# A change to a kernel

A Trainium2 kernel in Tile. Each change is traced through the code before it is run; then its result is given, and at the end why.

## The inputs

From the reference program:

~~~python
D_MODEL = 1024
BATCH = 1
SEQ = 512
DEPTH = 1
CHUNK = 64
HEAD_DIM = 64
N_HEADS_A = 8
N_HEADS_B = 8
WIDTH_A = N_HEADS_A * HEAD_DIM
WIDTH_B = N_HEADS_B * HEAD_DIM
LEFT_CHUNKS = 8
BAND = (LEFT_CHUNKS + 1) * CHUNK
MAX_REL = 128
N_REL = 2 * MAX_REL + 1
SB_BLOCK = 128
N_EXPERTS = 16
N_GROUPS = 4
EXPERTS_PER_GROUP = N_EXPERTS // N_GROUPS
TOP_K = 2
D_EXPERT = 512
ALPHA = (2 * DEPTH) ** 0.25
BETA_INIT = (8 * DEPTH) ** -0.25
LN_EPS = 1e-5
SPLIT_A = 3 * WIDTH_A
SPLIT_B = SPLIT_A + 3 * WIDTH_B
PROJ_COLS = SPLIT_B + 2 * D_MODEL
kernel_name = "hybrid_chunked_relpos_stickbreaking_grouped_moe_deepnorm"
_drawn_inputs = setup_inputs
def setup_inputs(seed: int = 0) -> dict:
    key = jax.random.key(seed)
    ks = jax.random.split(key, 16)
    f32 = jnp.float32
    col_scale = np.ones((PROJ_COLS,), np.float32)
    col_scale[2 * WIDTH_A:3 * WIDTH_A] = BETA_INIT
    col_scale[SPLIT_A + 2 * WIDTH_B:SPLIT_B] = BETA_INIT
    x = jax.random.normal(ks[0], (BATCH, SEQ, D_MODEL), f32)
    w_in = jax.random.normal(ks[1], (DEPTH, D_MODEL, PROJ_COLS), f32) * D_MODEL ** -0.5 * jnp.asarray(col_scale)
    rel_bias = jax.random.normal(ks[2], (DEPTH, N_HEADS_A, N_REL), f32) * 0.1
    w_up_a = jax.random.normal(ks[3], (DEPTH, WIDTH_A, D_MODEL), f32) * WIDTH_A ** -0.5 * BETA_INIT
    w_up_b = jax.random.normal(ks[4], (DEPTH, WIDTH_B, D_MODEL), f32) * WIDTH_B ** -0.5 * BETA_INIT
    w_out = jax.random.normal(ks[5], (DEPTH, D_MODEL, D_MODEL), f32) * D_MODEL ** -0.5 * BETA_INIT
    ln1_g = 1.0 + 0.02 * jax.random.normal(ks[6], (DEPTH, D_MODEL), f32)
    ln1_b = 0.02 * jax.random.normal(ks[7], (DEPTH, D_MODEL), f32)
    w_router = jax.random.normal(ks[8], (D_MODEL, N_EXPERTS), f32) * D_MODEL ** -0.5
    b_router = 0.01 * jax.random.normal(ks[9], (N_EXPERTS,), f32)
    w_gate = jax.random.normal(ks[10], (DEPTH, N_EXPERTS, D_MODEL, D_EXPERT), f32) * D_MODEL ** -0.5 * BETA_INIT
    w_up = jax.random.normal(ks[11], (DEPTH, N_EXPERTS, D_MODEL, D_EXPERT), f32) * D_MODEL ** -0.5 * BETA_INIT
    w_down = jax.random.normal(ks[12], (DEPTH, N_EXPERTS, D_EXPERT, D_MODEL), f32) * D_EXPERT ** -0.5 * BETA_INIT
    ln2_g = 1.0 + 0.02 * jax.random.normal(ks[13], (DEPTH, D_MODEL), f32)
    ln2_b = 0.02 * jax.random.normal(ks[14], (DEPTH, D_MODEL), f32)
    return {"x": x, "w_in": w_in, "rel_bias": rel_bias, "w_up_a": w_up_a, "w_up_b": w_up_b,
            "w_out": w_out, "ln1_g": ln1_g, "ln1_b": ln1_b, "w_router": w_router,
            "b_router": b_router, "w_gate": w_gate, "w_up": w_up, "w_down": w_down,
            "ln2_g": ln2_g, "ln2_b": ln2_b}
def setup_inputs(seed=0):
    import zlib
    import numpy as np
    out = dict(_drawn_inputs(seed))
    spreads = {}
    factors = {'rel_bias': 8.0, 'w_up_a': 4.006, 'b_router': 16.346, 'ln2_g': 7.529, 'ln2_b': 7.885}
    for name, (base, spread) in spreads.items():
        noise = np.random.default_rng([zlib.crc32(name.encode()), seed]).standard_normal(out[name].shape)
        drawn = base * np.exp(spread * noise) if base else spread * noise
        out[name] = __import__('jax').numpy.asarray(drawn.astype(out[name].dtype))
    for name, factor in factors.items():
        out[name] = (out[name] * factor).astype(out[name].dtype)
    return out
~~~

## The kernel

This version passes the check below. Parts that the changes do not touch are left out, as marked.

~~~python
from contextlib import ExitStack
import concourse.bass as bass
import concourse.tile as tile
from concourse import mybir
from concourse._compat import with_exitstack
F32 = mybir.dt.float32
F32R = mybir.dt.float32r
BF = mybir.dt.bfloat16
I32 = mybir.dt.int32
AF = mybir.ActivationFunctionType
OP = mybir.AluOpType
AX = mybir.AxisListType
P = 128
S = 512
D = 1024
KT = D // P
NT = S // P
HD = 64
NE = 16
DE = 512
CAP = 128
ALPHA = 2.0 ** 0.25
EPS = 1e-5
SCALE = HD ** -0.5
NEG = -1.0e30
BIG = 16384
TINY = 2.0 ** -126
NG = 8
NRAW = 23
NRAW3 = 11
AHEAD = 4
GATHERS = ((2, 1),), ((2, 1),), (), ((1, 0), (2, 1))
RAW1 = 2
EARLY = 2
RING = 4
NXG = 2
LASTP = 180
WARM = 8
WARM2 = 8
WARM3 = 4
WARM4 = 2
NWO1 = 2
@with_exitstack
def kernel_body(ctx: ExitStack, tc: tile.TileContext, xT, x, wq, wv, relr, wupa, wupb, wout,
                      ln1g, ln1b, wrt, brt, gbc, wg, wu, wd, ln2g, ln2b, out):
    nc = tc.nc
    PSUM = bass.MemoryType.PSUM
    def sb(name, bufs=1, side="left"):
        return tc.tile_pool(name=name, bufs=bufs, side=side, reuse_waits="tile")
    def ps(name):
        return tc.tile_pool(name=name, bufs=1, space=PSUM, reuse_waits="tile")
    const = ctx.enter_context(sb("const"))
    ring = ctx.enter_context(sb("ring"))
    dram = ctx.enter_context(tc.tile_pool(name="dram", bufs=1, space=bass.MemoryType.DRAM))
    ctx.enter_context(nc.allow_non_contiguous_dma(reason="row layouts"))
    x1d = dram.tile([S, D], F32, name="x1d")
    x1k = dram.tile([S, D], F32, name="x1k")
    jp = const.tile([P, P], I32, name="jp")
    nc.gpsimd.iota(jp, pattern=[[1, P]], base=0, channel_multiplier=-1)
    ident = const.tile([P, P], F32, name="ident")
    nc.vector.tensor_scalar(ident, jp, 0.0, None, op0=OP.is_equal)
    identb = const.tile([P, P], BF, name="identb")
    nc.vector.tensor_scalar(identb, jp, 0.0, None, op0=OP.is_equal)
    sbmask = const.tile([P, P], BF, name="sbmask")
    nc.vector.tensor_scalar(sbmask, jp, 0.0, NEG, op0=OP.is_ge, op1=OP.mult)
    tri = const.tile([P, P], BF, name="tri")
    nc.vector.tensor_scalar(tri, jp, 0.0, None, op0=OP.is_gt)
    mhalf = const.tile([P, 1], F32, name="mhalf")
    nc.gpsimd.memset(mhalf, -0.5)
    ones = const.tile([P, P], BF, name="ones")
    nc.gpsimd.memset(ones, 1.0)
    onesf = const.tile([P, P], F32, name="onesf")
    nc.gpsimd.memset(onesf, 1.0)
    slots = const.tile([P, P], F32, name="slots")
    nc.gpsimd.iota(slots, pattern=[[1, P]], base=1, channel_multiplier=0,
                   allow_small_or_imprecise_dtypes=True)
    off4 = const.tile([P, NT], F32, name="off4")
    nc.gpsimd.iota(off4, pattern=[[-P, NT]], base=1, channel_multiplier=0,
                   allow_small_or_imprecise_dtypes=True)
    c4 = const.tile([P, 4], F32, name="c4")
    nc.gpsimd.iota(c4, pattern=[[-1, 4]], base=4, channel_multiplier=0, allow_small_or_imprecise_dtypes=True)
    tie = const.tile([P, 4, 4], F32, name="tie")
    nc.gpsimd.iota(tie, pattern=[[-1, 4], [1, 4]], base=0, channel_multiplier=0, allow_small_or_imprecise_dtypes=True)
    nc.vector.tensor_scalar(tie, tie, 0.0, -TINY, op0=OP.is_lt, op1=OP.mult)
    tokf = const.tile([P, NT, NE], F32, name="tokf")
    nc.gpsimd.iota(tokf, pattern=[[P, NT], [0, NE]], base=BIG, channel_multiplier=1,
                   allow_small_or_imprecise_dtypes=True)
    part = const.tile([P, 1], BF, name="part")
    nc.gpsimd.iota(part, pattern=[[0, 1]], base=0, channel_multiplier=1, allow_small_or_imprecise_dtypes=True)
    aux = const.tile([P, NT], BF, name="aux")
    nc.gpsimd.iota(aux, pattern=[[P, NT]], base=-BIG, channel_multiplier=0,
                   allow_small_or_imprecise_dtypes=True)
    ordered, pe_order = [False], [False]
    def ko(ins):
        pe = pe_order[0] and ins.ins.engine == mybir.EngineType.PE
        return tc.keep_in_program_order(ins) if ordered[0] or pe else ins
    def split_hi(raw, eng="a"):
        hi = ring.tile([P, 1024], F32R, name="whi", bufs=RING)
        lo = ring.tile([P, 1024], F32R, name="wlo", bufs=RING)
        if eng == "a":
            ko(nc.scalar.activation(hi, raw, AF.Copy))
        else:
            ko(nc.vector.tensor_copy(hi, raw))
        return raw, hi, lo
    def split_lo(raw, hi, lo, eng="v"):
        e = nc.vector if eng == "v" else nc.gpsimd
        ko(e.tensor_tensor(lo, raw, hi.bitcast(F32), op=OP.subtract))
        return hi, lo
    def split(raw, eng="a", leng="v"):
        return split_lo(*split_hi(raw, eng), leng)
    def split_w(src):
        raw = raw1.tile([P, 1024], F32, name="raw", bufs=RAW1)
        nc.sync.dma_start(raw, src)
        return split(raw)
    def busy(o, n):
        for _ in range(n):
            ko(nc.tensor.matmul(o.rearrange("p (k f) -> p k f", k=4), ones, ones[:, None, :].to_broadcast([P, 4, P]),
                                start=True, stop=True))
    def mm3(o, ahi, alo, bhi, blo, start, stop):
        ko(nc.tensor.matmul(o, ahi, bhi, start=start, stop=False))
        ko(nc.tensor.matmul(o, ahi, blo, start=False, stop=False))
        ko(nc.tensor.matmul(o, alo, bhi, start=False, stop=stop))
    e_r1 = ExitStack()
    raw1 = e_r1.enter_context(sb("raw1", side="right"))
    e_o = ExitStack()
    opool = e_o.enter_context(sb("o", side="right"))
    e_x = ExitStack()
    xpool = e_x.enter_context(sb("xt", side="right"))
    e_g = ExitStack()
    gpool = e_g.enter_context(sb("gates", side="right"))
    e_at = ExitStack()
    at = e_at.enter_context(sb("at", side="right"))
    aps = e_at.enter_context(ps("aps"))
    xhi = xpool.tile([P, KT, S], F32R, name="xhi")
    xlo = xpool.tile([P, KT, S], F32R, name="xlo")
    VT = []
    OH = [opool.tile([P, 4, S], F32R, name=f"ohi{b}") for b in range(2)]
    OL = [opool.tile([P, 4, S], F32R, name=f"olo{b}") for b in range(2)]
    def load_x(c, first):
        raw = at.tile([P, 1024], F32, name="xr", bufs=2)
        if c == 0:
            w = raw1.tile([P, 1024], F32, name="raw", bufs=RAW1)
            hi = ring.tile([P, 1024], F32R, name="whi", bufs=RING)
            lo = ring.tile([P, 1024], F32R, name="wlo", bufs=RING)
            parts = [slice(0, 512), slice(512, 1024)]
        else:
            parts = [slice(0, 1024)]
        for k, cs in enumerate(parts):
            n = 2 // len(parts)
            nc.sync.dma_start(raw[:, cs].rearrange("p (k t) -> p k t", k=n),
                              xT[(2 * c + k) * P:(2 * c + k + n) * P].rearrange("(k p) t -> p k t", p=P))
            if c == 0:
                nc.scalar.dma_start(w[:, cs], first[:, cs])
        for k in range(2):
            cs = slice(k * 512, (k + 1) * 512)
            nc.scalar.activation(xhi[:, 2 * c + k], raw[:, cs], AF.Copy)
            nc.vector.tensor_tensor(xlo[:, 2 * c + k], raw[:, cs], xhi[:, 2 * c + k].bitcast(F32), op=OP.subtract)
            if c == 0:
                nc.scalar.activation(hi[:, cs], w[:, cs], AF.Copy)
                nc.vector.tensor_tensor(lo[:, cs], w[:, cs], hi[:, cs].bitcast(F32), op=OP.subtract)
        return (hi, lo) if c == 0 else None
    def values(b):
        VT.append(at.tile([P, NT, 512], F32, name=f"v{b}"))
        acc = [aps.tile([P, 512], F32, name="s" if i < 2 else "tp", bufs=2) for i in range(NT)]
        for c in range(4):
            w = load_x(c, wv[b, c]) if b == 0 else None
            hi, lo = w or split_w(wv[b, c])
            for k in range(2):
                for i in range(NT):
                    kt = 2 * c + k
                    ts = slice(i * P, (i + 1) * P)
                    mm3(acc[i], xhi[:, kt, ts], xlo[:, kt, ts], hi[:, k * 512:(k + 1) * 512],
                        lo[:, k * 512:(k + 1) * 512], kt == 0, kt == KT - 1)
        for i in range(NT):
            nc.scalar.activation(VT[b][:, i], acc[i], AF.Copy)
    def project(col, done, psum=None):
        st = {}
        def step(kt):
            if kt == 0:
                st["w"] = split_w(wq[col])
                st["o"] = psum() if psum else aps.tile([P, S], F32, name="pj", bufs=3)
            hi, lo = st["w"]
            cs = slice(kt * P, (kt + 1) * P)
            mm3(st["o"], hi[:, cs], lo[:, cs], xhi[:, kt], xlo[:, kt], kt == 0, kt == KT - 1)
            if kt == KT - 1:
                done(st["o"])
        return [lambda kt=kt: step(kt) for kt in range(KT)]
    def qk_proj(b, pr):
        heads = [[], []]
        sgn = -SCALE if b == 0 else SCALE
        def q_done(pq):
            for h in range(2):
                hs = slice(h * HD, (h + 1) * HD)
                q = at.tile([P, S], F32R, name="q", bufs=4)
                nc.scalar.activation(q[0:HD], pq[hs], AF.Copy, scale=sgn)
                nc.vector.scalar_tensor_tensor(q[HD:P], pq[hs], sgn, q[0:HD].bitcast(F32),
                                               op0=OP.mult, op1=OP.subtract)
                heads[h].append(q)
        def k_done(pk):
            for h in range(2):
                hs = slice(h * HD, (h + 1) * HD)
                k1 = at.tile([P, S], F32R, name="k1", bufs=4)
                k2 = at.tile([P, S], F32R, name="k2", bufs=4)
                for z in range(2):
                    nc.scalar.activation(k1[z * HD:(z + 1) * HD], pk[hs], AF.Copy)
                for z in range(2):
                    nc.vector.tensor_tensor(k2[z * HD:(z + 1) * HD], pk[hs], k1[0:HD].bitcast(F32),
                                            op=OP.subtract)
                heads[h] += [k1, k2]
        return project(12 * b + pr, q_done), project(12 * b + 4 + pr, k_done), heads
    def scores(hd, i, mask):
        q, k1, k2 = hd
        n = (i + 1) * P
        nn = max(n, 256)
        s = aps.tile([P, S], F32, name="s", bufs=2)
        qs = q[:, i * P:(i + 1) * P]
        ko(nc.tensor.matmul(s[:, :nn], qs, k1[:, :nn], start=True, stop=False))
        ko(nc.tensor.matmul(s[:, :nn], qs, k2[:, :nn], start=False, stop=not mask))
        if mask:
            ko(nc.tensor.matmul(s[:, n - P:n], identb, sbmask, start=False, stop=True))
        return s
    class Head:
        def __init__(self, b, pr, h, hd):
            self.b, self.h, self.head, self.hd = b, h, 2 * pr + h, hd
            self.p, self.off = [], 0
        def S(self, i):
            (self.softmax if self.b == 0 else self.sticks)(i)
        def softmax(self, i):
            if i == 0:
                self.tb = at.tile([P, S], F32, name="bt", bufs=2)
                nc.sync.dma_start(self.tb, relr[self.head])
                nc.gpsimd.tensor_scalar(self.tb, self.tb, -1.0, 1.0, op0=OP.mult, op1=OP.mult)
                nc.gpsimd.memset(self.tb[0:HD, S - HD:S], -NEG)
                self.st = at.tile([P, 3, NT], F32, name="st", bufs=2)
# ... lines 235 to 237 left out
            l = at.tile([P, S], F32, name="l", bufs=2)
            nc.vector.tensor_tensor_reduce(l[:, :n], s[:, :n], self.tb[:, S - n:], scale=1.0, scalar=-NEG,
                                           op0=OP.add, op1=OP.min, accum_out=st[:, 0, i:i + 1])
            p = at.tile([P, S], F32, name="p", bufs=6)
# ... lines 242 to 246 left out
        def sticks(self, i):
            n = (i + 1) * P
            s = scores(self.hd, i, True)
            kp = at.tile([P, S], F32, name="l", bufs=2)
            nc.scalar.activation(kp[:, :n], s[:, :n], AF.Sigmoid, scale=-1.0)
            bt = at.tile([P, S], F32, name="bt", bufs=2)
            nc.scalar.activation(bt[:, :n], s[:, :n], AF.Sigmoid)
            g = at.tile([P, S], F32, name="g", bufs=2)
            nc.vector.tensor_tensor_scan(g[:, :n][:, ::-1], kp[:, :n][:, ::-1], kp[:, :n][:, ::-1],
                                         1.0, op0=OP.mult, op1=OP.bypass)
            p = at.tile([P, S], F32, name="p", bufs=6)
# ... lines 258 to 260 left out
        def T(self, u):
            if u == 0:
                self.pT = at.tile([P, 1280], F32, name="pT", bufs=2)
            tp = aps.tile([P, S], F32, name="tp", bufs=2)
# ... lines 265 to 274 left out
        def V(self, pv):
            hs = slice(self.h * HD, (self.h + 1) * HD)
            cs = slice(self.head * HD, (self.head + 1) * HD)
            off = 0
            for j in range(NT):
                n = S - j * P
                ko(nc.tensor.matmul(pv[hs, j * P:], VT[self.b][:, j, cs], self.pT[:, off:off + n],
                                    start=j == 0, stop=j == NT - 1))
                off += n
    logits = []
    def gate(c, b, g, psum=None):
        def done(pg):
            if phase[0]:
                nc.scalar.activation(g, pg, AF.Sigmoid)
            else:
                nc.scalar.activation(g, pg, AF.Copy)
                logits.append(g)
        return project(24 + 8 * b + c, done, psum)
    early, queue, phase = {}, [], [0]
    for n in range(NG):
        c, b = divmod(n, 2)
        early[c, b] = gpool.tile([P, S], F32, name=f"ge{n}")
        queue += gate(c, b, early[c, b])
    def run(steps, n=KT):
        for f in steps[:n]:
            f()
        del steps[:n]
    pe_order[0] = True
    pairs = [(b, pr) for b in range(2) for pr in range(4)]
    busy(aps.tile([P, S], F32, name="pv", bufs=1), WARM)
# ... lines 305 to 310 left out
    def products(k):
        b, pr = pairs[k // 2]
        if k % 2 == 0:
            pvs.append(aps.tile([P, S], F32, name="pv", bufs=1))
        heads_[k].V(pvs[-1])
        if k % 2:
            nc.scalar.activation(OH[b][:, pr], pvs[-1], AF.Copy)
            nc.vector.tensor_tensor(OL[b][:, pr], pvs[-1], OH[b][:, pr].bitcast(F32), op=OP.subtract)
    pvs = []
    for k in range(2 * len(pairs)):
# ... lines 321 to 325 left out
        H = Head(b, pr, k % 2, heads[k % 2])
        if k % 2 == 0:
            nxt = None
            if k // 2 + 1 < len(pairs):
                Q, K, nxt = qk_proj(*pairs[k // 2 + 1])
                F = [Q, K]
            else:
                F = [queue, queue]
# ... lines 334 to 375 left out
    xn = [raw3.tile([P, D], F32, name=f"raw{NRAW + 8 + i}") for i in range(NT - 1)]
    xn.append(x1p.tile([P, D], F32, name="xn"))
    lnw = x1p.tile([P, 2, D], F32, name="lnw")
    nc.scalar.dma_start(lnw[:, 0], ln1g.to_broadcast([P, D]))
    nc.scalar.dma_start(lnw[:, 1], ln1b.to_broadcast([P, D]))
    wr = mp.tile([P, KT, NE], F32, name="wr")
    nc.scalar.dma_start(wr, wrt.rearrange("(k p) e -> p k e", p=P))
    gb = mp.tile([P, 2, KT], F32, name="gb")
    nc.scalar.dma_start(gb, gbc)
    br = mp.tile([1, NE], F32, name="br")
    nc.scalar.dma_start(br, brt)
    wrb = mp.tile([P, KT, NE], F32, name="wrb")
# ... lines 388 to 391 left out
    MH, ML = ([raw3.tile([P, KT, P], F32R, name=f"raw{NRAW + 2 * i + n}") for i in range(NT)] for n in range(2))
    rsum = mp.tile([P, 2, NE], F32, name="rsum")
# ... lines 394 to 396 left out
    pgb = mps.tile([P, 2, NE], F32, name="tx")
    nc.tensor.matmul(pgb, onesf, rsum, start=True, stop=True)
    gbw = mp.tile([P, 2, NE], F32, name="gbw")
    nc.vector.tensor_copy(gbw, pgb)
    wo = []
    for c2 in range(KT // 2):
        gates = {}
        for c in (2 * c2, 2 * c2 + 1):
            for b in range(2):
                if (c, b) in early:
                    g = early[c, b]
                else:
                    g = mp.tile([P, S], F32, name=f"g{b}", bufs=2)
                    run(gate(c, b, g, lambda: mps.tile([P, S], F32, name="a", bufs=3)))
                gates[c, b] = g
        for b, wup in enumerate((wupa, wupb)):
            hi, lo = split_w(wup[c2])
            for c in (2 * c2, 2 * c2 + 1):
                g = gates[c, b]
                pu = mps.tile([P, S], F32, name="a", bufs=3)
# ... lines 417 to 434 left out
    xgb = [keep.tile([P, D], F32, name=f"xg{j}") for j in range(NXG)]
    loaded, nbig = [], [0]
    nwo = 8 - NWO1
    rota = [*range(nwo, NRAW), *range(nwo)]
    rota += [NRAW + n for n in (0, 1, 2, 3, 8, 4, 5, 6, 9, 7, 10)]
    def slot(n):
        return n if n < nwo else rota[(n - nwo) % len(rota)]
    def place(n, dt=F32):
        return (rawp if n < NRAW else raw3).tile([P, 1024], dt, name=f"raw{n}")
    def big(dt=F32):
        n = slot(nbig[0])
        nbig[0] += 1
        return place(n, dt)
    def load2(src):
        raw = big()
        nc.sync.dma_start(raw, src)
        return raw
# ... lines 452 to 461 left out
    def prefetch(hold=False, queue=nc.sync):
        n = len(loaded)
        if n < len(stream):
            raw = big() if n >= NXG else xgb[n]
            if hold:
                ko(nc.gpsimd.memset(raw[0:1, 0:1], 0.0))
            o = raw if len(stream[n].shape) == 2 else raw.rearrange("p (k f) -> p k f", k=2)
            ko(queue.dma_start(o, stream[n]))
            loaded.append(raw)
    used = []
    def next_w(hi=False, low=None):
        n = len(used)
        k = n % 12
        if hi:
            used.append(n)
            return split_hi(loaded[n])
        pool = n < LASTP and k in (1, 4, 9)
        r = split(loaded[n], "v" if k == 3 and n > 8 else "a", low or ("g" if pool else "v"))
        used.append(n)
        if n >= 4:
            prefetch()
        return r
    po = [mps.tile([P, 512], F32, name="o", bufs=4) for _ in range(NT)]
# ... lines 485 to 492 left out
    stt = [mp.tile([P, 2, 6], F32, name=f"lnst{i}") for i in range(NT)]
    def residual(i, hf, po):
        hs = slice(hf * 512, (hf + 1) * 512)
        ko(nc.vector.scalar_tensor_tensor(xn[i][:, hs], xn[i][:, hs], ALPHA, po, op0=OP.mult, op1=OP.add))
        ko(nc.vector.bn_stats(stt[i][:, hf], xn[i][:, hs]))
    for i in range(NT):
        residual(i, 0, po[i])
    wo = [split(r) for r in wo_raw[4 - NWO1:]]
    for _ in range(NRAW + NXG):
        prefetch()
    def small(name, dt=F32):
        return mp.tile([P, NT, NE], dt, name=name)
    lofs = small("lofs")
    lg = keep.tile([P, NT, NE], F32, name="lg")
    mb = keep.tile([P, NT, NE], BF, name="mb")
    pos = keep.tile([P, NT, NE], F32, name="pos")
    vmax = keep.tile([P, NT], F32, name="vmax")
    rs = keep.tile([P, NT], F32, name="rs")
    idx = keep.tile([P, NE], I32, name="idx")
    lp = mps.tile([P, 2, NT, NE], F32, name="tx")
    mvs = []
    def bc(t, n):
        return t[:, :, None].to_broadcast([P, NT, n])
    xts = {}
    def router_t(i, hf):
        tp = mps.tile([P, 512], F32, name="a", bufs=3)
        for k in range(4):
            kt = 4 * hf + k
            ko(nc.tensor.transpose(tp[:, k * P:(k + 1) * P], xn[i][:, kt * P:(kt + 1) * P], ident))
        xt = xts[i, hf] = mp.tile([P, 512], F32, name=f"g{hf}", bufs=2)
        if hf and i == NT - 1:
            for cs in (slice(0, 256), slice(256, 512)):
                ko(nc.scalar.activation(xt[:, cs], tp[:, cs], AF.Copy))
        else:
            ko(nc.scalar.activation(xt, tp, AF.Copy))
    def router_m(i, hf):
        for k in range(4):
            ko(nc.tensor.matmul(lp[:, hf, i], xts[i, hf][:, k * P:(k + 1) * P], wr[:, 4 * hf + k],
                                start=k == 0, stop=k == 3))
    def norm_stats(i):
        mv = mp.tile([P, 4], F32, name="lnmv", bufs=4)
        mvs.append(mv)
        ko(nc.vector.bn_aggr(mv[:, 0:2], stt[i].rearrange("p a b -> p (a b)")))
        ko(nc.vector.tensor_scalar(mv[:, 1:2], mv[:, 1:2], EPS, None, op0=OP.add))
        ko(nc.gpsimd.tensor_tensor(rs[:, i:i + 1], mv[:, 1:2], mhalf, op=OP.pow))
    def offset_mean(i):
        ko(nc.vector.scalar_tensor_tensor(lofs[:, i], gbw[:, 0], mvs[i][:, 0:1], lp[:, 0, i],
                                          op0=OP.mult, op1=OP.subtract))
    def offsets(i):
        mv = mvs[i]
        ko(nc.vector.tensor_tensor(mv[:, 2:3], mv[:, 1:2], rs[:, i:i + 1], op=OP.mult))
        ko(nc.vector.scalar_tensor_tensor(lofs[:, i], gbw[:, 1], mv[:, 2:3], lofs[:, i],
                                          op0=OP.mult, op1=OP.subtract))
    x1s = xn
    def norm(i):
        mv = mvs[i]
        ko(nc.vector.scalar_tensor_tensor(mv[:, 3:4], mv[:, 0:1], -1.0, rs[:, i:i + 1], op0=OP.mult, op1=OP.mult))
        ko(nc.scalar.activation(xn[i], xn[i], AF.Identity, bias=mv[:, 3:4], scale=rs[:, i:i + 1]))
        for k, op in enumerate((OP.mult, OP.add)):
            for hs in (h0, h1):
                ko(nc.gpsimd.tensor_tensor(xn[i][:, hs], xn[i][:, hs], lnw[:, k, hs], op=op))
    def store(d, i, hs=slice(0, D)):
        ko(nc.sync.dma_start(d[i * P:(i + 1) * P, hs], x1s[i][:, hs]))
    pp = mps.tile([P, NT, NE], F32, name="o", bufs=4)
    def route(i):
# ... lines 558 to 560 left out
        gm, en, og, d, c, rk = (mp.tile([P] + sh, F32, name=n) for n, sh in (
            ("gm", [4]), ("en", [4]), ("og", [4]), ("d", [4, 4, 4]), ("c", [4, 4, 4]), ("rk", [4, 4])))
        kk = mp.tile([P, 1], F32, name="kk")
# ... lines 564 to 573 left out
    def positions(i):
        ko(nc.tensor.matmul(pp[:, i], tri, mb[:, i], start=True, stop=i == 0))
        for j in range(i):
            ko(nc.tensor.matmul(pp[:, i], ones, mb[:, j], start=False, stop=j == i - 1))
        ko(nc.vector.scalar_tensor_tensor(pos[:, i], pp[:, i], 1.0, mb[:, i], op0=OP.add, op1=OP.mult))
    def slot_onehot(e, oh=None, a=0, b=NT):
        if oh is None:
            oh = (ep if e % 3 == 2 else keep).tile([P, NT, P], BF, name=f"oh{e % 3}")
        ko(nc.vector.tensor_tensor(oh[:, a:b], slots[:, None, :].to_broadcast([P, b - a, P]),
                                   pos[:, a:b, e:e + 1].to_broadcast([P, b - a, P]), op=OP.is_equal))
        return oh
    def slot_rows(e, oh, pi):
        for i in range(NT):
            ko(nc.tensor.matmul(pi, oh[:, i], part, start=i == 0, stop=False))
            ko(nc.tensor.matmul(pi, oh[:, i], aux[:, i:i + 1], start=False, stop=i == NT - 1))
    def slot_tables(a, b, ohs, psum, tag):
        n = 3 if ohs else 5
        pi = psum.tile([P, b - a, n], F32, **tag)
        for e in range(a, b):
            oh = ohs[e] if ohs else lateoh.pop(e)
            for i in range(NT):
                ko(nc.tensor.matmul(pi[:, e - a], oh[:, i], wp[:, i, e, :n], start=i == 0, stop=i == NT - 1))
        if not ohs:
            rows = keep.tile([P, b - a, 1], F32, name="rows")
            ko(nc.vector.tensor_reduce(rows, pi[:, :, 3:5], axis=AX.X, op=OP.add))
            ko(nc.vector.tensor_scalar(idx[:, a:b], rows[:, :, 0], float(BIG), None, op0=OP.add))
        ko(nc.vector.tensor_reduce(wsl[:, a:b], pi[:, :, 0:3], axis=AX.X, op=OP.add))
    lateoh = {}
    p2 = {}
    def out_proj(i, a, b):
        ts = slice(i * P, (i + 1) * P)
        if a == 0:
            p2[i] = mps.tile([P, 512], F32, name="o", bufs=4)
        for kt in range(a, b):
            hi, lo = wo[kt // 2]
            ws = slice((kt % 2) * 512, (kt % 2 + 1) * 512)
            mm3(p2[i], MH[i][:, kt], ML[i][:, kt], hi[:, ws], lo[:, ws], kt == 0, kt == KT - 1)
        if b == KT:
            residual(i, 1, p2[i])
    ordered[0] = True
    h0, h1 = slice(0, 512), slice(512, D)
    for i in range(NT):
# ... lines 616 to 644 left out
        if i == 2:
            ohs = [slot_onehot(e, None, 0, 2) for e in range(2)]
        if i < NT - 1:
            for n in range(EARLY + (i == 1)):
# ... lines 649 to 659 left out
    for e in range(2):
        slot_onehot(e, ohs[e], 2, 3)
    ko(nc.vector.scalar_tensor_tensor(x1s[3][:, h0], x1s[3][:, h0], rs[:, 3:4], lnw[:, 1, h0], op0=OP.mult, op1=OP.add))
    ko(nc.scalar.activation(x1s[3][:, h1], x1s[3][:, h1], AF.Copy, scale=rs[:, 3:4]))
# ... lines 664 to 669 left out
    def gather(e):
        ko(nc.gpsimd.indirect_dma_start(
            out=xgb[e % NXG], out_offset=None, in_=x1d,
            in_offset=bass.IndirectOffsetOnAxis(ap=idx[:, e:e + 1], axis=0),
            bounds_check=S - 1, oob_is_err=False))
    pis = []
    for e in range(2):
        slot_onehot(e, ohs[e], 3, 4)
        pis.append(mps.tile([P, 1], F32, name="o", bufs=4))
        slot_rows(e, ohs[e], pis[e])
    for e in range(2):
        ko(nc.vector.tensor_scalar(idx[:, e:e + 1], pis[e], float(BIG), None, op0=OP.add))
    busy(mps.tile([P, 512], F32, name="a", bufs=3), WARM2)
# ... lines 683 to 687 left out
    pr = keep.tile([P, NT, NE], F32, name="pr")
    ko(nc.vector.tensor_tensor(pr, lg, bc(vmax, NE), op=OP.subtract))
    ko(nc.vector.tensor_tensor(pr, pr, bc(rs, NE), op=OP.mult))
    ko(nc.scalar.activation(pr, pr, AF.Exp))
    pc = mps.tile([P, NE], F32, name="o", bufs=4)
    for i in range(NT):
        ko(nc.tensor.matmul(pc, ones, mb[:, i], start=i == 0, stop=i == NT - 1))
    ci = keep.tile([P, 1], I32, name="ci")
    cm = mp.tile([P, 1], F32, name="cm")
# ... lines 697 to 699 left out
    ep = ctx.enter_context(sb("ep"))
    eps_ = ctx.enter_context(ps("eps"))
    for n in range(NRAW3 - NT * EARLY):
        prefetch()
# ... lines 704 to 708 left out
    wet = keep.tile([P, NE, NT], F32, name="wet")
    wp = keep.tile([P, NT, NE, 5], BF, name="wp")
    nc.gpsimd.tensor_copy(wp[:, :, :, 3], part[:, None, :].to_broadcast([P, NT, NE]))
    nc.gpsimd.tensor_copy(wp[:, :, :, 4], bc(aux, NE))
    wsl = keep.tile([P, NE], F32, name="wsl")
    def token_weights():
        sm = ep.tile([P, NT, 1], F32, name="sm")
        rest = wet.rearrange("p e t -> p t e")
        for k, out in enumerate((pr, rest)):
            ko(nc.vector.tensor_reduce(sm, pr, axis=AX.X, op=OP.add))
            ko(nc.vector.reciprocal(sm, sm))
            ko(nc.vector.scalar_tensor_tensor(out, pr, (1.0, 1.0 / ALPHA)[k], sm.to_broadcast([P, NT, NE]),
                                              op0=OP.mult, op1=OP.mult))
            if k == 0:
                ko(nc.vector.tensor_tensor(pr, pr, mb, op=OP.mult))
        for k in range(3):
            ko(nc.vector.tensor_copy(wp[:, :, :, k], rest))
            if k < 2:
                new = ep.tile([P, NT, NE], F32, name=f"rest{k}")
                ko(nc.vector.tensor_tensor(new, rest, wp[:, :, :, k], op=OP.subtract))
                rest = new
    xgt = {}
    def transpose_x(e, hf):
        gh, gl = xgt[e, hf] = [ep.tile([P, 4, P], F32R, name=n, bufs=3) for n in ("gh", "gl")]
        xg = xgb[e % NXG]
        tp = eps_.tile([P, 512], F32, name="tx")
        for k in range(4):
            kt = 4 * hf + k
            ko(nc.tensor.transpose(tp[:, k * P:(k + 1) * P], xg[:, kt * P:(kt + 1) * P], ident))
        t3_ = tp.rearrange("p (k t) -> p k t", k=4)
        ko(nc.scalar.activation(gh, t3_, AF.Copy))
        ko(nc.vector.tensor_tensor(gl, t3_, gh.bitcast(F32), op=OP.subtract))
    def weights():
        return pre.pop(0)[-2:]
    def ahead(**kw):
        if len(used) < len(stream) and len(pre) < RING - 1:
            pre.append(next_w(**kw))
    yhl = []
    def split_y(py, hf, part):
        ws = slice(hf * 512, (hf + 1) * 512)
        if part == 0:
            ko(nc.scalar.activation(yhl[0][:, ws], py[hf], AF.Copy))
            return
        ko(nc.vector.tensor_tensor(yhl[1][:, ws], py[hf], yhl[0][:, ws].bitcast(F32), op=OP.subtract))
    def down(e, hh, hl):
        py = [eps_.tile([P, 512], F32, name=f"py{j}") for j in range(2)]
        def mm(c, hf, hi, lo):
            ws = slice(hf * 512, (hf + 1) * 512)
            mm3(py[hf], hh[:, c], hl[:, c], hi[:, ws], lo[:, ws], c == 0, c == 3)
        if e == NE - 1:
            w4 = []
            for hf in range(2):
                for c in range(4):
                    if hf == 0:
                        w = pre.pop(0)
                        if c > 1:
                            split_lo(*w)
                        w4.append(w[-2:])
                    mm(c, hf, *w4[c])
                    if hf == 0:
                        ahead(hi=True)
                if hf == 0:
                    yhl.extend(big(F32R) for _ in range(2))
                    for part in range(2):
                        split_y(py, 0, part)
            return py
        for c in range(4):
            if e + 2 < NE and c in (0, 2):
                transpose_x(e + 2, c // 2)
            hi, lo = weights()
            for hf in range(2):
                mm(c, hf, hi, lo)
            ahead()
        y = ep.tile([P, D], F32, name="y")
        for hf in range(2):
            ko(nc.scalar.activation(y[:, hf * 512:(hf + 1) * 512], py[hf], AF.Copy))
        ko(nc.gpsimd.indirect_dma_start(
            out=x1d, out_offset=bass.IndirectOffsetOnAxis(ap=idx[:, e:e + 1], axis=0),
            in_=y, in_offset=None, bounds_check=S - 1, oob_is_err=False, compute_op=OP.add))
    def general():
        names = [slot(nbig[0] + n) for n in range(6)]
        nbig[0] += 6
        def at_(n, shape=None):
            t = place(names[n])
            return t if shape is None else t[:, :shape[0] * shape[1]].rearrange("p (k t) -> p k t", k=shape[0])
        with tc.If(cnt > CAP):
            ov = ep.tile([P, NT, NE], F32, name="ov")
            nc.vector.tensor_scalar(ov, pos, float(CAP), -float(BIG), op0=OP.is_gt, op1=OP.mult)
            nc.vector.tensor_tensor(ov, ov, tokf, op=OP.add)
            oi = ep.tile([P, NE, NT], I32, name="oi")
            nc.vector.tensor_copy(oi.rearrange("p e t -> p t e"), ov)
            oid = dram.tile([P, NE, NT], I32, name="oid")
            nc.gpsimd.dma_start(oid, oi)
            wed = dram.tile([P, NE, NT], F32, name="wed")
            nc.gpsimd.dma_start(wed, wet)
            with tc.For_i(0, NE, 1) as ei:
                oe = ep.tile([P, 1, NT], I32, name="oe")
                nc.gpsimd.dma_start(oe, oid[:, bass.ds(ei, 1)])
                we = ep.tile([P, 1, NT], F32, name="we")
                nc.gpsimd.dma_start(we, wed[:, bass.ds(ei, 1)])
                for i in range(NT):
                    xi = at_(0)
                    nc.gpsimd.dma_start(xi, x1k[i * P:(i + 1) * P])
                    gx = at_(1, (KT, P))
                    for hf in range(2):
                        tp = eps_.tile([P, 512], F32, name="tx")
                        for k in range(4):
                            kt = 4 * hf + k
                            nc.tensor.transpose(tp[:, k * P:(k + 1) * P], xi[:, kt * P:(kt + 1) * P], ident)
                        nc.vector.tensor_copy(gx[:, 4 * hf:4 * hf + 4], tp.rearrange("p (k t) -> p k t", k=4))
                    gu = [eps_.tile([P, DE], F32, name=f"py{j}") for j in range(2)]
                    for w, src in enumerate((wg, wu)):
                        for c in range(4):
                            wt = at_(2 + c % 2, (2, DE))
                            nc.gpsimd.dma_start(wt, src[bass.ds(ei, 1), 2 * c * P:(2 * c + 2) * P].rearrange(
                                "o (k p) f -> p (o k) f", p=P))
                            for k in range(2):
                                kt = 2 * c + k
                                nc.tensor.matmul(gu[w], gx[:, kt], wt[:, k], start=kt == 0, stop=kt == KT - 1)
                    hg = at_(4)[:, :DE]
                    nc.scalar.activation(hg, gu[0], AF.Silu)
                    nc.vector.tensor_tensor(hg, hg, gu[1], op=OP.mult)
                    tp = eps_.tile([P, 512], F32, name="tx")
                    for k in range(4):
                        nc.tensor.transpose(tp[:, k * P:(k + 1) * P], hg[:, k * P:(k + 1) * P], ident)
                    ht = at_(1, (4, P))
                    nc.vector.tensor_copy(ht, tp.rearrange("p (k t) -> p k t", k=4))
                    y = at_(5)
                    for hf in range(2):
                        yp = eps_.tile([P, 512], F32, name="th")
                        for c in range(2):
                            wt = at_(2 + c % 2, (2, 512))
                            nc.gpsimd.dma_start(wt, wd[bass.ds(ei, 1), 2 * c * P:(2 * c + 2) * P,
                                                       hf * 512:(hf + 1) * 512].rearrange(
                                                           "o (k p) f -> p (o k) f", p=P))
                            for k in range(2):
                                nc.tensor.matmul(yp, ht[:, 2 * c + k], wt[:, k],
                                                 start=c + k == 0, stop=c + k == 2)
                        nc.scalar.activation(y[:, hf * 512:(hf + 1) * 512], yp, AF.Copy,
                                             scale=we[:, 0, i:i + 1])
                    nc.gpsimd.indirect_dma_start(
                        out=x1d, out_offset=bass.IndirectOffsetOnAxis(ap=oe[:, 0, i:i + 1], axis=0),
                        in_=y, in_offset=None, bounds_check=S - 1, oob_is_err=False,
                        compute_op=OP.add)
    def hidden_last():
        hh = ep.tile([P, 4, P], F32R, name="hh")
        hl = ep.tile([P, 4, P], F32R, name="hl")
        tps = []
        for z in range(2):
            hs = slice(z * 256, (z + 1) * 256)
            ko(nc.vector.scalar_tensor_tensor(h[:, hs], pgu[1][:, hs], wsl[:, NE - 1:], h[:, hs],
                                              op0=OP.mult, op1=OP.mult))
            tps.append(eps_.tile([P, 2, P], F32, name=("th", "tx")[z]))
            for k in range(2):
                ko(nc.tensor.transpose(tps[z][:, k], h[:, hs][:, k * P:(k + 1) * P], ident))
            ko(nc.scalar.activation(hh[:, 2 * z:2 * z + 2], tps[z], AF.Copy))
        split_lo(*pre[1])
        for z in range(2):
            ks = slice(2 * z, 2 * z + 2)
            ko(nc.vector.tensor_tensor(hl[:, ks], tps[z], hh[:, ks].bitcast(F32), op=OP.subtract))
        return hh, hl
    def hidden_t(h):
        tp = eps_.tile([P, 512], F32, name="th")
        for k in range(4):
            ko(nc.tensor.transpose(tp[:, k * P:(k + 1) * P], h[:, k * P:(k + 1) * P], ident))
        hh = ep.tile([P, 4, P], F32R, name="hh")
        hl = ep.tile([P, 4, P], F32R, name="hl")
        t3_ = tp.rearrange("p (k t) -> p k t", k=4)
        ko(nc.scalar.activation(hh, t3_, AF.Copy))
        ko(nc.vector.tensor_tensor(hl, t3_, hh.bitcast(F32), op=OP.subtract))
        return hh, hl
    lnw2, base = [], []
    def final_select():
        sel = big(F32R)[:, :S]
        gid = ep.tile([P, NT + 1], F32, name="gid")
        ko(nc.vector.tensor_copy(gid[:, NT:], idx[:, NE - 1:]))
        ko(nc.vector.tensor_scalar(gid[:, :NT], off4, gid[:, NT:], None, op0=OP.add))
        for i in range(NT):
            ko(nc.vector.tensor_scalar(sel[:, i * P:(i + 1) * P], slots, gid[:, i:i + 1], None, op0=OP.is_equal))
        return sel
    def final_loads():
        for i in range(NT):
            base.append(big())
            nc.sync.dma_start(base[i], x1d[i * P:(i + 1) * P])
        lnw2.extend(big() for _ in range(2))
    transpose_x(0, 0)
    for e in range(NE):
        pgu = [eps_.tile([P, DE], F32, name=n, bufs=2) for n in ("pg", "pu")]
        for c in range(8):
            if c == 2 and e:
                hid = hidden_t(h)
            if e == 0 and c in (2, 4, 6):
                transpose_x(c // 4, c // 2 % 2 if c < 4 else c // 2 % 2)
            if c == AHEAD and e:
                down(e - 1, *hid)
            late = e + 3 < NE
            if e == 0 and c == 1:
                token_weights()
            if e == 0 and c == 3:
                slot_tables(0, 2, ohs, eps_, dict(name="th"))
                for n in (2, 3):
                    lateoh[n] = slot_onehot(n)
            if e == 0 and c == 5:
                slot_tables(2, 4, {}, eps_, dict(name="th"))
            if c == 6 and late and e:
                slot_tables(e + 3, e + 4, {}, eps_, dict(name="th"))
            hi, lo = weights()
            gh, gl = xgt[e, c // 4]
            for k in range(2):
                kt = c // 2 * 2 + k
                ws = slice(k * 512, (k + 1) * 512)
                mm3(pgu[c % 2], gh[:, kt % 4], gl[:, kt % 4], hi[:, ws], lo[:, ws], kt == 0, kt == KT - 1)
            last = e == NE - 1
            if c == (6 if last else 7):
                h = ep.tile([P, DE], F32, name="h")
                ko(nc.scalar.activation(h, pgu[0], AF.Silu))
            if c == 7 and not last:
                ko(nc.vector.scalar_tensor_tensor(h, pgu[1], wsl[:, e:e + 1], h, op0=OP.mult, op1=OP.mult))
            ahead(hi=last and c > 5)
            if e == NE - 1 and c == 1:
                sel = final_select()
            if c == 3 and e and late:
                lateoh[e + 3] = slot_onehot(e + 3)
            for n in GATHERS[e % 4]:
                if c == (n[1] if e else 5) and e + n[0] < NE:
                    gather(e + n[0])
            if last and c == 5:
                ordered[0] = False
                general()
                ordered[0] = True
                final_loads()
    busy(eps_.tile([P, 512], F32, name="py1"), WARM3)
    hid = hidden_last()
    busy(eps_.tile([P, 512], F32, name="py1"), WARM4)
    py = down(NE - 1, *hid)
    pf, xos = {}, []
    mvs = [ep.tile([P, 8], F32, name="mv", bufs=4) for _ in range(NT)]
    sqs = [big() for _ in range(2)]
    def combine(i, hf):
        ws = slice(hf * 512, (hf + 1) * 512)
        if hf == 0:
            pf[i, hf] = eps_.tile([P, 512], F32, name=("pg", "pu")[i % 2], bufs=2)
        else:
            pf[i, hf] = eps_.tile([P, 512], F32, name=("th", "tx", "py0", "py1")[i])
        for n in range(2):
            ko(nc.tensor.matmul(pf[i, hf], sel[:, i * P:(i + 1) * P], yhl[n][:, ws], start=n == 0, stop=n == 1))
    def norm_add(i, hf):
        ws = slice(hf * 512, (hf + 1) * 512)
        mv = mvs[i]
        ko(nc.vector.tensor_tensor_reduce(base[i][:, ws], pf[i, hf], base[i][:, ws], scale=1.0, scalar=0.0,
                                          op0=OP.add, op1=OP.add, accum_out=mv[:, hf:hf + 1]))
        if hf == 0:
            ko(nc.gpsimd.tensor_scalar(mv[:, 5:6], mv[:, 0:1], -2.0 / D, 1.0, op0=OP.mult, op1=OP.mult))
    def norm_mean(i):
        mv = mvs[i]
        ko(nc.gpsimd.tensor_scalar(mv[:, 2:3], mv[:, 0:1], mv[:, 1:2], -1.0 / D, op0=OP.add, op1=OP.mult))
    def norm_square(i, hf):
        mv = mvs[i]
        ws = slice(hf * 512, (hf + 1) * 512)
        ko(nc.scalar.activation(sqs[i % 2][:, ws], base[i][:, ws], AF.Square, bias=mv[:, 5:6],
                                accum_out=mv[:, 3 + hf:4 + hf]))
        if hf == 1:
            ko(nc.scalar.activation(mv[:, 6:7], mv[:, 5:6], AF.Square, bias=mv[:, 2:3], scale=-1.0))
    def norm_gain(i):
        xos.append(big())
        ko(nc.vector.scalar_tensor_tensor(xos[i], base[i], mvs[i][:, 2:3], lnw2[0], op0=OP.add, op1=OP.mult))
    def norm_dev(i):
        mv = mvs[i]
        ko(nc.gpsimd.tensor_scalar(mv[:, 3:4], mv[:, 3:4], mv[:, 4:5], 1.0 / D, op0=OP.add, op1=OP.mult))
        ko(nc.gpsimd.tensor_scalar(mv[:, 3:4], mv[:, 3:4], mv[:, 6:7], EPS / ALPHA ** 2, op0=OP.subtract, op1=OP.add))
        ko(nc.gpsimd.tensor_tensor(mv[:, 7:8], mv[:, 3:4], mhalf, op=OP.pow))
    def norm_out(i, hf, eng):
        xo = xos[i]
        ws = slice(hf * 512, (hf + 1) * 512)
        rstd = mvs[i][:, 7:8]
        if eng == "g":
            ko(nc.scalar.activation(xo[:, ws], xo[:, ws], AF.Copy, scale=rstd))
            ko(nc.gpsimd.tensor_tensor(xo[:, ws], xo[:, ws], lnw2[1][:, ws], op=OP.add))
        else:
            ko(nc.vector.scalar_tensor_tensor(xo[:, ws], xo[:, ws], rstd, lnw2[1][:, ws], op0=OP.mult, op1=OP.add))
        ko((nc.scalar if i == 1 else nc.sync).dma_start(out[i * P:(i + 1) * P, ws], xo[:, ws]))
    for src, t in zip((ln2g, ln2b), lnw2):
        ko(nc.vector.memset(t[0:1, 0:1], 0.0))
        nc.sync.dma_start(t, src.to_broadcast([P, D]))
    for i in range(NT):
        combine(i, 0)
    split_y(py, 1, 0)
    norm_add(0, 0)
    split_y(py, 1, 1)
    for i in range(NT):
        combine(i, 1)
    norm_square(0, 0)
    norm_add(1, 0)
    norm_square(1, 0)
    norm_add(2, 0)
    norm_add(0, 1)
    norm_mean(0)
    norm_square(0, 1)
    norm_add(3, 0)
    norm_add(1, 1)
    norm_mean(1)
    norm_dev(0)
    norm_square(1, 1)
    norm_gain(0)
    norm_dev(1)
    norm_add(2, 1)
    norm_mean(2)
    norm_out(0, 0, "g")
    norm_square(2, 0)
    norm_gain(1)
    norm_square(2, 1)
    norm_add(3, 1)
    norm_mean(3)
    norm_dev(2)
    norm_out(0, 1, "g")
    norm_square(3, 0)
    norm_square(3, 1)
    norm_out(1, 1, "v")
    norm_gain(2)
    norm_gain(3)
    norm_dev(3)
    norm_out(1, 0, "g")
    for i in (2, 3):
        for hf in range(2):
            norm_out(i, hf, "v")
def kernel(x, w_in, rel_bias, w_up_a, w_up_b, w_out, ln1_g, ln1_b, w_router, b_router,
           w_gate, w_up, w_down, ln2_g, ln2_b):
    import numpy as np
    import concourse.bacc as bacc
    from concourse.bass_utils import run_bass_kernel_spmd
    c = np.ascontiguousarray
    x2 = x[0]
    w = w_in[0]
    wq = c(w.reshape(KT, P, 40, P).transpose(2, 1, 0, 3)).reshape(40, P, 1024)
    wv = np.stack([w[:, 1024:1536], w[:, 2560:3072]])
    wv = c(wv.reshape(2, 4, 2, P, 512).transpose(0, 1, 3, 2, 4)).reshape(2, 4, P, 1024)
    rel = np.clip(384 + np.arange(P)[:, None] - np.arange(S)[None, :], -128, 128) + 128
    relr = c(rel_bias[0][:, rel])
    def up(a):
        return c(a[0].reshape(4, P, 4, 256).transpose(2, 1, 0, 3)).reshape(4, P, 1024)
    wo = c(w_out[0].reshape(4, 2, P, 2, 512).transpose(3, 0, 2, 1, 4)).reshape(2, 4, P, 1024)
    host = {
        "xT": c(x2.T), "x": c(x2), "wq": wq, "wv": wv, "relr": relr, "wupa": up(w_up_a),
        "wupb": up(w_up_b), "wout": wo, "ln1g": c(ln1_g), "ln1b": c(ln1_b), "wrt": c(w_router),
        "brt": c(b_router.reshape(1, NE)),
        "gbc": c(np.stack([ln1_g.reshape(KT, P).T, ln1_b.reshape(KT, P).T], axis=1)), "wg": c(w_gate[0]), "wu": c(w_up[0]), "wd": c(w_down[0]),
        "ln2g": c(ln2_g), "ln2b": c(ln2_b),
    }
    nc = bacc.Bacc("TRN2", target_bir_lowering=False, num_devices=1)
    arrays, args = {}, []
    for name, a in host.items():
        arrays[f"in_{name}_dram"] = a
        args.append(nc.dram_tensor(f"in_{name}_dram", a.shape, mybir.dt.from_np(a.dtype),
                                   kind="ExternalInput").ap())
    args.append(nc.dram_tensor("out_0_dram", (S, D), F32, kind="ExternalOutput").ap())
    with tile.TileContext(nc, schedule_with_timeline_sim=True) as tc:
        kernel_body(tc, *args)
    r = run_bass_kernel_spmd(nc, [arrays], core_ids=[0])
    return r.results[0]["out_0_dram"].reshape(1, S, D)
~~~

## The check

Each version is built for the chip and then run in the instruction-level simulator with its race detector on. The run must end, and the outputs must be finite and agree with the reference within bounds. A version can fail by a data race, a semaphore race, a deadlock, NaN or inf, wrong values, a read of memory that it has not written, or a refusal by the build. The simulator fills memory that was never written with NaN and refuses most reads of bytes that still belong to an earlier tile. Tile gives a tile its slot at its first write; tiles of one tag take their slots in the order in which the code first writes them, while other ready work may be reordered; a deadlock over slots is found when the kernel is built. The race detector takes semaphore waits and drains, with what follows from them, as order. Queue order serves between TensorE's matmuls and transposes, except in the row-tile case below; on another engine it does not order a compute instruction's write after an earlier compute instruction's read, whatever the distance. It also counts as data races, when nothing orders them, two engines on one PSUM bank and 32-partition quadrant, reads included; two matmuls from different row tiles of one tiling mode into one bank and quadrant; and two Pool instructions in which different Q7 cores both read or both write the same 16 partitions, the cores being counted from each operand's start partition. A wait on an engine's compute instruction covers its earlier compute instructions. Most reads of SBUF or PSUM bytes last written under another tensor's name are refused, padding included.

## Change 1, to the kernel above

~~~diff
--- before.py
+++ after.py
@@ -26,14 +26,14 @@
 BIG = 16384
 TINY = 2.0 ** -126
 NG = 8
-NRAW = 23
+NRAW = 22
 NRAW3 = 11
 AHEAD = 4
-GATHERS = ((2, 1),), ((2, 1),), (), ((1, 0), (2, 1))
+GATHERS = ((3, 0),), ((3, 0),), ((2, 3), (3, 3)), ()
 RAW1 = 2
 EARLY = 2
 RING = 4
-NXG = 2
+NXG = 3
 LASTP = 180
 WARM = 8
 WARM2 = 8
~~~

### Trace

1. The diff has one hunk with three altered constants.
 - `NRAW = 23` becomes 22: one fewer weight slot in `rawp`. The `raw{n}` names in `raw3` and `rota` shift with it.
 - `GATHERS` is rewritten: it sets which expert's rows are gathered, and when, which touches `idx`, `xgb` and `x1d`.
 - `NXG = 2` becomes 3: `xgb` gets a third 4 KiB per-partition tile `xg2` in `keep`. Both `xgb[e % NXG]` and `raw = big() if n >= NXG else xgb[n]` follow it.

2. Slots. `nwo = 8 - NWO1` is 6. `rota` is now 6..21, then 0..5, then 22 plus (0,1,2,3,8,4,5,6,9,7,10), which is 33 entries. The first loop, `for _ in range(NRAW + NXG)`, still runs 25 times: three loads into `xgb` and 22 `big()` calls, taking slots 6..21 and 0..5. The next `big()` gives 22, which `place` puts in `raw3` as `raw22`. `xn` uses `raw{NRAW + 8 + i}`, now 30..32, and `MH`/`ML` use 22..29. Do names collide across the pools? No: `n < NRAW` separates them, and the names move together.

3. Space. `rawp` loses 4096 bytes per partition and `keep` gains 4096. The lines that open these pools are left out, so no total can be formed; the growth nets to zero where both are open.

4. Reuse of `xgb` by weights. `stream[0]`, `[1]` and `[2]` land in `xg0..xg2`. Rows that a gather skips as out of bounds then hold finite weights under the same tile name, so the third buffer has a writer. That closes for NaN, but it also means `xg2` holds weights until some gather replaces them.

5. The gathers by hand, from `if c == (n[1] if e else 5) and e + n[0] < NE`.
 - e=0, c=5: gather(3) into xg0.
 - e=1, c=0: gather(4) into xg1.
 - e=2, c=3: gather(4) into xg1 again, then gather(5) into xg2.
 - e=3: none.
 - e=4, c=0: gather(7). e=5, c=0: gather(8). e=6, c=3: gather(8) and gather(9).
 - e=12, c=0: gather(15). e=13 and e=14 would exceed 15 and are dropped.
 The old table gave 2; 3; none; 4 and 5, then 6; 7; none; 8 and 9: each expert once.

6. Is every buffer free when overwritten? x0 is transposed before the loop and at e=0, c=2, ahead of gather(3). x1 is transposed at e=0, c=4 and c=6, ahead of gather(4) at e=1. x2 is transposed inside `down(0)` at e=1, c=4, ahead of gather(5). No overwrite arrives too early here.

7. Are the offsets written before each gather reads them? `gather(e)` reads `idx[:, e:e + 1]`. Writers: `for e in range(2)` fills columns 0 and 1; `slot_tables(2, 4, ...)` at e=0, c=5 fills 2 and 3, ahead of gather(3) in the same trip. Column 4 is filled by `slot_tables(e + 3, e + 4, ...)` under `if c == 6 and late and e`, so at e=1, c=6. The new gather(4) is at e=1, c=0, six trips earlier. `lateoh[4]` itself is built only at e=1, c=3. No printed line writes `idx[:, 4:5]` earlier. Dependency tracking cannot help: in the code the read comes first, so the later write is merely held behind it. The offset bytes are unwritten on every schedule. Likewise gather(8) at e=5, c=0 precedes column 8's write at e=5, c=6.

8. Could `oob_is_err=False` make that read harmless? It governs the row that an offset selects, not whether the offset was initialised. Even if garbage offsets were skipped and the second gather(4) repaired xg1, step 9 remains.

9. Are all experts gathered? The loop never calls gather(2), (6), (10) or (14). Lines 683 to 687 are left out, but they precede the loop, where `idx` column 6 does not yet exist. Expert 6 is transposed at e=5, c=4 from xg0, whose last gather was expert 3's rows; gather(9) comes only at e=6. Its `wsl` weights then multiply another expert's tokens, so the values are wrong.

10. Does an early scatter spoil a gather within a group? gather(3) at e=0 precedes `down(0)` at e=1, c=4; gather(7) at e=4, c=0 precedes `down(4)` at e=5, c=4. This holds for the gathers that exist; `route` is partly left out.

11. Weighing. The uninitialised offset read at e=1, c=0 is certain and comes while the kernel runs. The missing gathers are also certain but would appear only in the compared outputs. The forecast is a refused read of unwritten `idx` bytes, with wrong values as the result if that read were tolerated.

Verdict before the run: it reads memory that it has not written, or goes out of bounds (chance of passing: 2 in 100).

### Result

The version read memory that it had not written, or went out of bounds.

~~~text
RuntimeError: Attempt to read data for sbuf tensor idx_3309 (id: 543) accessed memory that's potentially conflicting with
  - xr_218 (line 140, id: 44)
~~~

## Trying a fix

Step 7 found it: `idx_3309` (id 543) is `idx`, whose column 4 gather(4) reads at e=1, c=0; its bytes last belonged to `xr_218` (line 140, id 44). Step 9's missing gathers share the `GATHERS` line. A repair needs each expert gathered once, after its column's write.

~~~diff
--- before.py
+++ after.py
@@ -30,5 +30,5 @@
 NRAW3 = 11
 AHEAD = 4
-GATHERS = ((3, 0),), ((3, 0),), ((2, 3), (3, 3)), ()
+GATHERS = ((2, 0), (3, 6)), ((3, 6),), ((3, 6),), ()
 RAW1 = 2
 EARLY = 2
~~~

Experts 2 and 3 are gathered at e=0, c=5; 4 and 5 at c=6 of e=1 and e=2; 6 at e=4, c=0; 7 at e=4, c=6; then the pattern repeats through 15. Each offset column is written earlier, each of three buffers is already transposed, and each group's gathers precede its first scatter. The build already accepted the space. Left-out routing lines and the new order of gathers against other groups' scatters are the remaining risk, a small one. Chance of passing: 88 in 100.

The patched version passed the check.

The run passes with only the `GATHERS` table altered, so the refused read came from that table; the message names `idx` but no column, and column 4 follows from the code. The patched version was not run on a chip. The patch cures the fault: each column is written before its gather, and each expert is gathered once. It gives up part of the intended lead: `gather(4)` moves from c=0 to c=6 of e=1. Building each one-hot and calling `slot_tables` one expert sooner would be another place to mend the early reads, but the four missing gathers would still have to be added. Neither fault's cure was tested alone.

## Why change 1 failed

The rule, from the check's text: most reads of SBUF or PSUM bytes last written under another tensor's name are refused. The old table never outran the writer: `gather(4)` came at e=3, after the write at e=1, c=6.

A chip would be harmed too, by the code (not run). `gather(5)` at e=2, c=3 and `gather(7)` at e=4, c=0 also precede their columns' writes, and neither is repeated, so stale offsets choose the rows, or lie out of bounds and leave the old rows in the buffer.

The trace in hindsight. The forecast was right. Step 7 decided it, and it holds.

Step 7 is incomplete: besides `gather(4)` and `gather(8)`, the reads by `gather(5)` at e=2, c=3, `gather(7)`, `gather(9)` and every later `(3, ...)` gather from e=4 on come before their writes at c=6.

Step 2's slot order rests on the left-out `wo_raw` loads; steps 9 and 10 name their left-out lines. The result settles the doubt in step 8: `oob_is_err=False` did not excuse the read. It does not test step 9, and the passing run mends both faults at once.

To carry over. When a table moves indirect gathers earlier or deepens their buffers, list for each expert the trip that writes its offset column and the trip that gathers it, and check that the write comes first and that every expert appears.
